# A change to a kernel

A Trainium2 kernel in raw Bass. Each change is traced through the code before it is run; then its result is given, and at the end why.

## The inputs

From the reference program:

~~~python
D_MODEL = 2048
BATCH = 1
SEQ = 512
DEPTH = 1
DEC_BATCH = 8
DEC_SEQ = 1
PAST_LEN = 4096
PAGE_SIZE = 128
D_HG = D_MODEL // 2
D_NSA = D_MODEL - D_HG
HG_DK = 128
HG_DV = 128
HG_HEADS = D_HG // HG_DK
HG_CHUNK = 32
NSA_DH = 64
NSA_HEADS = D_NSA // NSA_DH
NSA_KV_HEADS = 4
NSA_GROUP = NSA_HEADS // NSA_KV_HEADS
KV_DIM = NSA_KV_HEADS * NSA_DH
CMP_L = 32
CMP_D = 16
CMP_R = CMP_L // CMP_D
CMP_HID = 2 * NSA_DH
SLC_L = 64
N_SEL = 16
WINDOW = 512
SLC_QBLK = 16
WIN_QBLK = 128
D_IN = 4 * D_HG + 2 * D_NSA + 6 * KV_DIM + 3 * NSA_HEADS
ALPHA = (2.0 * DEPTH) ** 0.25
BETA = (8.0 * DEPTH) ** -0.25
LN_EPS = 1e-5
RMS_EPS = 1e-6
FORCED_SCORE = 1e4
kernel_name = 'hymba_hgrn2_nsa_decode_step'
_drawn_inputs = setup_inputs
def setup_inputs(seed: int = 0) -> dict:
    key = jax.random.key(seed)
    ks = jax.random.split(key, 16)
    nrm = jax.random.normal
    f32 = jnp.float32
    n_pages = PAST_LEN // PAGE_SIZE
    n_pool = (DEC_BATCH * n_pages * 5) // 4
    win_buf = min(WINDOW, PAST_LEN)
    x_prompt = nrm(ks[0], (BATCH, SEQ, D_MODEL), f32)
    x_sample = nrm(ks[1], (DEC_BATCH, DEC_SEQ, D_MODEL), f32)
    cache_kv = nrm(ks[2], (DEPTH, n_pool, PAGE_SIZE, 4, NSA_KV_HEADS, NSA_DH), f32)
    cache_win = nrm(ks[3], (DEPTH, DEC_BATCH, win_buf, 2, NSA_KV_HEADS, NSA_DH), f32)
    state_hgrn = 0.5 * nrm(ks[4], (DEPTH, DEC_BATCH, HG_HEADS, HG_DK, HG_DV), f32)
    page_table = jax.random.permutation(ks[5], n_pool)[:DEC_BATCH * n_pages].reshape(DEC_BATCH, n_pages).astype(jnp.int32)
    w_in = nrm(ks[6], (DEPTH, D_MODEL, D_IN), f32) * D_MODEL ** -0.5
    hg_lb = nrm(ks[7], (DEPTH + 1, D_HG), f32)
    hg_norm_g = 1.0 + 0.02 * nrm(ks[8], (DEPTH, D_HG), f32)
    cmp_w1 = nrm(ks[9], (DEPTH, 2, CMP_L, NSA_DH, CMP_HID), f32) * (CMP_L * NSA_DH) ** -0.5
    cmp_w2 = nrm(ks[10], (DEPTH, 2, CMP_HID, NSA_DH), f32) * CMP_HID ** -0.5
    cmp_pe = 0.5 * nrm(ks[11], (DEPTH, 2, CMP_L, NSA_DH), f32)
    w_out = nrm(ks[12], (DEPTH, D_MODEL, D_MODEL), f32) * (BETA * D_MODEL ** -0.5)
    ln_g = 1.0 + 0.02 * nrm(ks[13], (DEPTH, D_MODEL), f32)
    ln_b = 0.02 * nrm(ks[14], (DEPTH, D_MODEL), f32)
    return {'x_prompt': x_prompt, 'x_sample': x_sample, 'cache_kv': cache_kv, 'cache_win': cache_win,
            'state_hgrn': state_hgrn, 'page_table': page_table, 'w_in': w_in, 'hg_lb': hg_lb,
            'hg_norm_g': hg_norm_g, 'cmp_w1': cmp_w1, 'cmp_w2': cmp_w2, 'cmp_pe': cmp_pe,
            'w_out': w_out, 'ln_g': ln_g, 'ln_b': ln_b}
def setup_inputs(seed=0):
    import zlib
    import numpy as np
    out = dict(_drawn_inputs(seed))
    spreads = {}
    factors = {'cache_kv': 7.487, 'hg_norm_g': 8.0, 'ln_g': 2.755, 'ln_b': 2.788}
    for name, (base, spread) in spreads.items():
        noise = np.random.default_rng([zlib.crc32(name.encode()), seed]).standard_normal(out[name].shape)
        drawn = base * np.exp(spread * noise) if base else spread * noise
        out[name] = jnp.asarray(drawn.astype(out[name].dtype))
    for name, factor in factors.items():
        out[name] = (out[name] * factor).astype(out[name].dtype)
    return out
~~~

## The kernel

This version passes the check below. Parts that the changes do not touch are left out, as marked.

~~~python
from contextlib import ExitStack
import numpy as np
import concourse.bass as bass
from concourse import mybir
F32 = mybir.dt.float32
I32 = mybir.dt.int32
U32 = mybir.dt.uint32
ALU = mybir.AluOpType
ACT = mybir.ActivationFunctionType
AX_X = mybir.AxisListType.X
P = 128
D = 2048
KT = D // P
SEQ = 512
NB = 8
T = SEQ + NB
TH = T // 2
NQT = SEQ // P
HG = 8
KVH, G, DH = 4, 4, 64
CL, CD = 32, 16
SL = 64
NSEL = 16
PAST, PAGE, NPAGE = 4096, 128, 32
NSUB = PAST // CD
# ... lines 26 to 28 left out
NBLK = PAST // SL
WIN = 512
LEVELS = (64, 32, 16, 8, 4, 2, 1)
# ... lines 32 to 37 left out
NQ, NKV, NG = 8, 12, 8
# ... lines 39 to 41 left out
C_ID, C_ONE, C_CAUS = 0, 128, 256
C_SLOT = 384
# ... lines 44 to 49 left out
C_EPS = C_OWN + 256
C_SUB = C_EPS + 2
# ... lines 52 to 89 left out
def _semaphores(nc, ctx, prefix=""):
    made = []
    def release():
        nc.clear_and_free_semaphores(made)
        nc.all_engine_barrier()
    def sem(name):
        made.append(nc.alloc_semaphore(prefix + name))
        return made[-1]
# ... lines 98 to 107 left out
def hgrn_phase(nc, io, keep):
    const, masks, oT = keep["const"], keep["masks"], keep["oT"]
    cst = lambda a, n: const[:, a:a + n]
    ident, ones = cst(C_ID, P), cst(C_ONE, P)
    with ExitStack() as ctx:
        sb = lambda name, shape, dt=F32: ctx.enter_context(nc.sbuf_tensor(name, shape, dt))
        ps = lambda name, shape: ctx.enter_context(nc.psum_tensor(name, shape, F32))
        sem = _semaphores(nc, ctx)
        xT, w = keep["xT"], keep["w"]
# ... lines 117 to 127 left out
        X = [sb(f"X{L}", [P, SEQ]) for L in LEVELS]
# ... lines 129 to 139 left out
        x_in, par_in, pgp_in = sem("x_in"), sem("par_in"), sem("pgp_in")
        w_in = [sem("w_in0"), sem("w_in1")]
        proj, evac = sem("proj"), sem("evac")
# ... lines 143 to 156 left out
        after = leads.after
# ... lines 158 to 162 left out
        def _(sp):
            sp.dma_start(lbin[:], io["hg_lb"]).then_inc(par_in, 16)
            sp.dma_start(normg[:], io["norm_g"]).then_inc(par_in, 16)
            sp.dma_start(const[:], io["const"]).then_inc(par_in, 16)
            sp.dma_start(masks[:], io["masks"]).then_inc(par_in, 16)
            sp.dma_start(w[0], io["w_in"][0]).then_inc(w_in[0], 16)
            for a in range(4):
                sp.dma_start(xT[:, 4 * a:4 * a + 4], io["xT"][:, 4 * a:4 * a + 4]).then_inc(x_in, 16)
            sp.dma_start(w[1], io["w_in"][1]).then_inc(w_in[1], 16)
            sp.dma_start(keep["pgp"][:], io["pages"].rearrange("o (c g) -> (o c) g", g=NPAGE // 2)).then_inc(pgp_in, 16)
# ... lines 173 to 205 left out
        def _(pe):
            def project(h, j, part):
# ... lines 208 to 216 left out
                if part == 1:
                    mm.then_inc(proj, 1)
            def turn_values(h):
# ... lines 220 to 227 left out
                nc.tensor.transpose(pO[0:NB, P:2 * P], hi[:, SEQ:T], ident).then_inc(s_t, 1)
# ... lines 229 to 273 left out
            def mean_squares(h):
# ... lines 275 to 277 left out
                nc.tensor.matmul(lev[:, 4, 0:NB], ones, sq[:, SEQ:T], start=True, stop=True).then_inc(ms, 1)
# ... lines 279 to 310 left out
        def _(act):
# ... lines 312 to 317 left out
            def first(h):
# ... lines 319 to 330 left out
                for n in range(7):
                    after(act, dlev, 7 * h + n + 1)
                    nc.scalar.activation(X[n][:], X[n][:], ACT.Exp).then_inc(elev, 1)
# ... lines 334 to 339 left out
            def norm(h):
                after(act, ms, h + 1)
                nc.scalar.activation(rs[:, 0:SEQ].rearrange("p (a b) -> p a b", a=4), lev[:, 0:4, :], ACT.Ln,
                                     scale=1.0 / P, bias=const[:, C_EPS:C_EPS + 1]).then_inc(lnm, 1)
                nc.scalar.activation(rs[:, SEQ:T], lev[:, 4, 0:NB], ACT.Ln,
                                     scale=1.0 / P, bias=const[:, C_EPS:C_EPS + 1]).then_inc(lnm, 1)
# ... lines 346 to 366 left out
        def _(v):
# ... lines 368 to 377 left out
            nc.vector.tensor_tensor(lbx[:, 0, :], lbx[:, 1, :], lbx[:, 2, :], ALU.add).then_inc(lb_r, 1)
# ... lines 379 to 384 left out
            def gates(h):
                nc.vector.tensor_copy(hp[:, 0:2].unsqueeze(2), lbx[:, 3:5, bass.ds(h, 1)])
                nc.vector.tensor_copy(hp[:, 2:3], normg[:, bass.ds(h, 1)]).then_inc(hp_ready, 1)
                after(v, exps, h + 1)
                after(v, hp_ready, h + 1)
                nc.vector.tensor_scalar(fT[:], en[:], hp[:, 1:2], hp[:, 0:1], ALU.mult, ALU.add).then_inc(fk1, 1)
                nc.vector.tensor_scalar(kT[:], ep[:], hp[:, 1:2], None, ALU.mult).then_inc(fk, 1)
                after(v, lf, h + 1)
                nc.vector.tensor_tensor_scan(A[:], masks[:, L_RST:L_RST + SEQ], logf[:], 0.0,
                                             ALU.mult, ALU.add).then_inc(scan, 1)
# ... lines 395 to 416 left out
            def decode_states(h):
# ... lines 418 to 425 left out
                nc.vector.tensor_tensor(Snew[:], Sold[:], spread(fT[:, SEQ:T], NB, P), ALU.mult).then_inc(sf, 1)
                after(v, sf, h + 1)
                after(v, outer, h + 1)
                nc.vector.tensor_tensor(Snew[:], Snew[:], lev[:], ALU.add).then_inc(snew, 1)
            def prompt_states(h):
# ... lines 431 to 433 left out
                for c in range(1, NQT):
                    after(v, st, 4 * h + c)
                    nc.vector.scalar_tensor_tensor(St[:, c, :], St[:, c - 1, :], EA[:, c * P + P - 1:c * P + P],
                                                   pM[:, c, :], ALU.mult, ALU.add).then_inc(st, 1)
            def level(h, c):
# ... lines 439 to 443 left out
                nc.vector.tensor_reduce(AT[:, c, :], M[:].rearrange("p n t -> p t n"), AX_X,
                                        ALU.add).then_inc(at, 1)
            def finish(h):
# ... lines 447 to 450 left out
                nc.vector.tensor_copy(osb[:, SEQ:T], pM[:, 0, 0:NB]).then_inc(o_e, 1)
# ... lines 452 to 469 left out
    def __init__(self, eng, sem, i, n, plain=None):
        self.eng, self.sem, self.start, self.n, self.k, self.plain = eng, sem, i * n, n, 0, plain
    def __call__(self, instruction, before_plain=False):
# ... lines 473 to 482 left out
def middle_phase(nc, io, keep):
    const, oT, gS, qS, ngS = (keep[n] for n in ("const", "oT", "gS", "qS", "ngS"))
    xT, w = keep["xT"], keep["w"]
    w1, w2p, w2v, hb = keep["w1"], keep["w2p"], keep["w2v"], keep["hb"]
    ident = const[:, C_ID:C_ID + P]
    STEPS, NU = 2 * G, 1 + 2 * NQT
    SLOTS, LAG_T, LAG_V = STEPS * NU + 3, 2, 3
    HEAD = NKV + 2
    order = [4 * HG + KV0 + s for s in range(NKV)] + [4 * HG + BG0, 4 * HG]
# ... lines 492 to 508 left out
    with ExitStack() as ctx:
        sb = lambda name, shape, dt=F32: ctx.enter_context(nc.sbuf_tensor(name, shape, dt))
        ps = lambda name, shape: ctx.enter_context(nc.psum_tensor(name, shape, F32))
        sem = _semaphores(nc, ctx, "m_")
# ... lines 513 to 517 left out
        q = [sb(f"mq{n}", [P, T]) for n in range(2)]
        ng = [sb(f"mng{n}", [P, T]) for n in range(2)]
        th = sb("th", [P, T])
        gN = sb("gN", [P, NQT, P])
        kcT, vc = sb("kcT_p", [P, 2, PCMP]), sb("vc_p", [32, KVH * DH])
# ... lines 523 to 532 left out
        bgT = flat[:, 2560:2560 + T]
        XT = flat[:, 0:2 * KVH * CD // 2 * PSUB].rearrange("p (a h j n) -> p a h j n", a=2, h=KVH, j=CD // 2)
        pj = ps("mpj", [P, 2, 512])
        pS = [ps(f"mpS{n}", [P, 2, 512]) for n in range(2)]
        pT, pO = ps("mpT", [P, 512]), ps("mpO", [P, 512])
        w_in, par_in, proj, evac = [sem("w_in0"), sem("w_in1")], sem("par_in"), sem("proj"), sem("evac")
        turned, copied, new_c, bg_s = sem("turned"), sem("copied"), sem("new_c"), sem("bg_s")
        rows_out, new_out = sem("rows_out"), sem("new_out")
        xc, w2z, w2s, bias, bias_r = sem("xc"), sem("w2z"), sem("w2s"), sem("bias"), sem("bias_r")
        hid, hsig, hs_r, kct, kc_r = sem("hid"), sem("hsig"), sem("hs_r"), sem("kct"), sem("kc_r")
        s_p, m_d, m_x, nm_r, p_e = sem("s_p"), sem("m_d"), sem("m_x"), sem("nm_r"), sem("p_e")
# ... lines 544 to 549 stand in the diff
                kind, hp = divmod(s, 2)
                return (Kr[:, (kind - 2) + hp, :] if kind in (2, 4) else
                        old[:, {0: 0, 1: 2, 3: 4, 5: 6}[kind] + hp, :])
            if s == NKV:
                return bgT
            for i in range(STEPS):
# ... lines 556 to 559 left out
        def bank(s):
            return pS[0] if s < HEAD and s % 2 else pj
        def before(s):
            return s - 2 if s <= HEAD else s - 1
        def unit(U):
            i, u = divmod(U, NU)
# ... lines 566 to 571 left out
        def _(sp):
# ... lines 573 to 575 left out
            def load(s):
                need(sp, proj, s - 1)
                sp.dma_start(w[s % 2], io["w_in"][order[s]]).then_inc(w_in[s % 2], 16)
            def rows(name, a, n):
                for c in range(NQT):
                    sp.dma_start(io[name][c * P:(c + 1) * P], NV[:, c, a:a + n]).then_inc(rows_out, 16)
            for s in range(2, len(order)):
                load(s)
                if s == 11:
                    sp.wait_ge(copied, 8)
                    rows("kv_prompt", 0, 1024)
                if s == 15:
                    sp.wait_ge(copied, 12)
                    rows("win_prompt", 1024, 512)
# ... lines 590 to 595 left out
        def _(pe):
            def project(s, a, b):
# ... lines 598 to 600 left out
                for k in range(a, b):
                    for n in range(2):
                        mm = nc.tensor.matmul(bank(s)[:, n, 0:TH], w[s % 2][:, k, :], xT[:, k, n * TH:(n + 1) * TH],
# ... lines 604 to 609 stand in the diff
                src, out = home(s), (pT, pO)[s % 2]
                for c in range(NQT):
                    mm = nc.tensor.transpose(out[:, c * P:(c + 1) * P], src[:, c * P:(c + 1) * P], ident)
                if s < NKV:
                    need(pe, new_c, s // 4)
                    mm = nc.tensor.transpose(pS[1][0:NB, 0, (s % 4) * P:(s % 4 + 1) * P], src[:, SEQ:T], ident)
# ... lines 616 to 621 stand in the diff
                                              start=(n == 0), stop=(n == CL // 2 - 1))
                mm.then_inc(bias, 1)
            def hidden(kind):
# ... lines 625 to 627 left out
                out = pS[1][:, 1, 0:256].rearrange("p (a h n) -> p a h n", a=2, h=KVH)
                for n in range(CL // 2):
                    r, jp = divmod(n, CD // 2)
# ... lines 631 to 633 left out
            def compressed():
                pe.wait_ge(hs_r, 2)
                pe.wait_ge(w2s, 2)
                out = pS[1][:, 1]
# ... lines 638 to 641 left out
                for h in range(KVH):
                    mm = nc.tensor.matmul(out[0:PCMP, 64 + h * DH:64 + (h + 1) * DH], hs[:, 1, h, :], w2v[:, 1, :],
                                          start=True, stop=True)
                mm.then_inc(kct, 1)
            def scores(U):
# ... lines 647 to 654 left out
                for qr in range(NQT) if br is None else (qt,):
                    for par in range(2):
                        rows = slice(par * DH, (par + 1) * DH)
# ... lines 658 to 664 left out
            def turn_weights(U, par):
# ... lines 666 to 674 left out
                if br is None:
                    for qr in range(NQT):
                        mm = nc.tensor.transpose(pT[0:PCMP, qr * P:(qr + 1) * P], cs[:, par, qr, 0:PCMP], ident)
                else:
                    for c in range(qt + 1):
                        mm = nc.tensor.transpose(pT[:, c * P:(c + 1) * P], Pb[U % 3][:, par, c * P:(c + 1) * P], ident)
                mm.then_inc(pt, 1)
            def values(U):
# ... lines 683 to 685 left out
                if br is None:
                    need(pe, fin, i)
                    for par in range(2):
                        h = 2 * hp + par
                        mm = nc.tensor.matmul(pO[par * DH:(par + 1) * DH, :], vc[0:PCMP, h * DH:(h + 1) * DH],
                                              PTc[0:PCMP, par, :], start=True, stop=False)
                else:
                    for c in range(NQT):
                        for par in range(2):
                            a = ((2 * br + 3) * 2 + hp) * P + par * DH
                            mm = nc.tensor.matmul(pO[par * DH:(par + 1) * DH, c * P:SEQ], NV[:, c, a:a + DH],
                                                  PT[:, br, par, 4 * c * P:(3 * c + 4) * P],
                                                  start=False, stop=(br == 1 and c == NQT - 1))
# ... lines 699 to 704 stand in the diff
                    biases()
                if s in (7, 8):
                    hidden(s - 7)
                if s == 10:
                    compressed()
                project(s, KT // 2, KT)
            for t in range(SLOTS):
                if t < STEPS * NU:
# ... lines 713 to 717 left out
                if 0 <= t - LAG_T < STEPS * NU:
# ... lines 719 to 721 left out
                if 0 <= t - LAG_T < STEPS * NU:
                    turn_weights(t - LAG_T, 1)
                U = t - LAG_V
                if 0 <= U < STEPS * NU and U % NU in (0, NQT, 2 * NQT):
                    values(U)
        @block.scalar
        def _(act):
            def empty(s):
                act.wait_ge(proj, s + 1)
                for i in range(2, STEPS):
                    if s == q_strip(i):
                        act.wait_ge(s_p, NU * (i - 1))
# ... lines 734 to 771 left out
            def bend(i):
                act.wait_ge(evac, ng_strip(i) + 1)
                need(act, ng_r, i)
                nc.scalar.activation(th[:], ng[i % 2][:], ACT.Tanh, scale=0.5).then_inc(th_r, 1)
# ... lines 776 to 781 left out
            for t in range(SLOTS):
# ... lines 783 to 787 left out
                if b == KT:
                    empty(s)
                    for i in range(STEPS):
# ... lines 791 to 793 left out
        def _(pool):
            for n in range(2 * KVH):
                par = n % 2
                pool.wait_ge(evac, n // 2 + 1)
                rows = (home(n // 2)[par * DH:(par + 1) * DH, 0:SEQ].rearrange("p (n j a) -> p a j n", j=CD // 2, a=2))
                for a in range(2):
                    nc.gpsimd.tensor_copy(XT[a * DH:(a + 1) * DH, n // KVH, n % KVH], rows[:, a]).then_inc(xc, 1)
# ... lines 801 to 804 left out
            for par in range(2):
                nc.gpsimd.tensor_copy(w2p[:, par, par * DH:(par + 1) * DH], w2v[:, 0, :]).then_inc(w2s, 1)
            def scale(U):
                i, hp, g, br, qt = unit(U)
                pool.wait_ge(rd_r, U + 1)
                for par in range(2):
                    if br is None:
                        nc.gpsimd.tensor_tensor(cs[:, par], cs[:, par],
                                                crd[:, par, :].unsqueeze(2).to_broadcast([P, NQT, 32]),
                                                ALU.mult).then_inc(sc_r, 1)
# ... lines 815 to 822 stand in the diff
            cm = keep["masks"][:, L_CM:L_CM + NQT * 32].rearrange("p (q n) -> p q n", q=NQT)
            V.tensor_scalar(cneg[:], cm, -NEG, NEG, ALU.mult, ALU.add).then_inc(cn, 1)
            V.memset(cs[:], 0.0).then_inc(cn, 1)
            def copy_rows(s):
# ... lines 827 to 829 left out
                if s % 4 == 3:
                    V.tensor_copy(kvn[:, (s - 3) * P:(s + 1) * P], pS[1][0:NB, 0, :]).then_inc(new_c, 1)
            def hidden():
                out = pS[1][:, 1, 0:256].rearrange("p (a h n) -> p a h n", a=2, h=KVH)
                v.wait_ge(bias_r, 1)
                for kind in range(2):
                    v.wait_ge(hsig, 2)
                    V.scalar_tensor_tensor(hs[:, kind], out[:, kind, :, 0:PCMP], hb[:, kind:kind + 1],
                                           sg[:, kind], ALU.add, ALU.mult).then_inc(hs_r, 1)
            def compressed():
                v.wait_ge(kct, 1)
                out = pS[1][:, 1]
                V.tensor_copy(kcT[:], out[:, 0:64].rearrange("p (a n) -> p a n", a=2)[:, :, 0:PCMP]).then_inc(kc_r, 1)
                V.tensor_copy(vc[0:PCMP, :], out[0:PCMP, 64:320]).then_inc(kc_r, 1)
            def top(U):
# ... lines 845 to 863 left out
                V.tensor_tensor(diag, diag, const[:, C_CAUS:C_CAUS + P].unsqueeze(1).to_broadcast([P, 2, P]),
                                ALU.add).then_inc(m_d, 1)
                v.wait_ge(m_d, U + 1)
                V.tensor_reduce(mx[b][:], pS[b][:, :, 0:n], AX_X, ALU.max).then_inc(m_x, 1)
                v.wait_ge(m_x, U + 1)
                V.tensor_scalar(nm[b][:], mx[b][:], -SCALE, None, ALU.mult).then_inc(nm_r, 1)
            def weigh(U):
# ... lines 871 to 873 left out
                if br is None:
# ... lines 875 to 878 left out
                    V.tensor_reduce(cden[:], cs[:].rearrange("p a q n -> p (a q) n")[:, :, 0:PCMP], AX_X,
                                    ALU.add).then_inc(c_w, 1)
# ... lines 881 to 900 left out
            def gate_path(i):
                v.wait_ge(th_r, i + 1)
                V.scalar_tensor_tensor(ng[i % 2][:], th[:], 1.0, ng[i % 2][:], ALU.add, ALU.mult).then_inc(ng_r, 1)
            def finish(i):
                v.wait_ge(pv, 3 * i + 3)
                v.wait_ge(ng_r, i + 1)
                V.tensor_scalar(ngS[:, i, :], ng[i % 2][:, SEQ:T], 0.5, None, ALU.mult)
                V.scalar_tensor_tensor(oT[:, HG + i, 0:SEQ], pO[:], 0.5, ng[i % 2][:, 0:SEQ], ALU.mult,
                                       ALU.mult).then_inc(fin, 1)
# ... lines 910 to 917 stand in the diff
                if s == 8:
                    hidden()
                if s == 10:
# ... lines 921 to 923 left out
            for t in range(SLOTS):
                if 0 <= t - 1 < STEPS * NU:
                    weigh(t - 1)
                if t < STEPS * NU:
                    top(t)
                    if t % NU == 0:
                        query_rows(t // NU)
                if 0 <= t - LAG_T < STEPS * NU:
                    empty_weights(t - LAG_T)
                i, u = divmod(t, NU)
# ... lines 934 to 937 left out
def decode_output_phase(nc, io, keep):
    const, oT, gS, qS, ngS = (keep[n] for n in ("const", "oT", "gS", "qS", "ngS"))
    w1, w2p, w2v, hb = (keep[n] for n in ("w1", "w2p", "w2v", "hb"))
    R = KVH * G
    NSLC = (NSEL - 1) * SL + 1
    NT = NSEL // 2
    HSUB, HP = NSUB // 2, NPAGE // 2
# ... lines 945 to 947 left out
    ident = const[:, C_ID:C_ID + P]
    cache = io["cache"]
    with ExitStack() as ctx:
# ... lines 951 to 957 stand in the diff
        kcT, vc = sb("kcT", [P, 2, NSUB]), sb("vc", [P, 2, KVH * DH])
        Kg, Vg = sb("Kg", [P, NT, KVH, DH]), sb("Vg", [P, NT, KVH, DH])
        Wt = sb("Wt", [P, WIN // P, 2 * KVH * DH])
        KgT = sb("KgT", [P, 2, NT * P])
        KwT = KgT[:, :, 0:WIN]
        qbd = [sb(f"qbd{n}", [P, 2, R]) for n in range(2)]
        pg, pw, pn = sb("pg", [R, NT * P]), sb("pw", [R, WIN]), sb("pn", [R, 260])
        PTc, PTg, PTw = sb("PTcd", [P, 2, R]), sb("PTg", [P, NT, R]), sb("PTw", [P, WIN // P, R])
        col = sb("col", [R, 16])
        acc, om = [sb(f"acc{n}", [R, KVH * DH]) for n in range(2)], sb("om", [R, KVH * DH])
# ... lines 968 to 982 stand in the diff
        pS = ps("dpS", [P, 1024])
        oh = pg[0:KVH].rearrange("p (s j) -> p s j", s=NSEL)
        wo = X[1], X[0]
        z = [XT[n // 2][:].rearrange("p j h n -> p (j h n)")[:, (n % 2) * D:(n % 2 + 1) * D] for n in range(NQT)]
        z.append(Kg[:].rearrange("p t h d -> p (t h d)"))
        gb = w1[:].rearrange("p k n e -> p k (n e)")
        yq = Vg[0:NB].rearrange("p t h d -> p (t h d)").rearrange("p (q n) -> p q n", q=NQ4)
        ys = KgT[0:NB, 0, 0:512]
# ... lines 991 to 998 stand in the diff
        tr, ev = [sem("tr0"), sem("tr1")], [sem("ev0"), sem("ev1")]
        hid, sgm, hs_r = ([sem(f"{n}{b}") for b in range(2)] for n in ("hid", "sgm", "hs"))
        k2, k2_e = sem("k2"), sem("k2_e")
# ... lines 1002 to 1009 left out
        mm_r, yp_r, yq_r, ys_r, add_r, adds_r = (sem(n) for n in ("mm", "yp", "yq", "ys", "add", "adds"))
        st_r, mv_r, ln_r, rs_r, cg_r, z_r = (sem(n) for n in ("st", "mv", "lnv", "rs", "cg", "z"))
        block = ctx.enter_context(nc.Block())
        PIECES = {
            (0, 3): "second", (1, 3): "second", (2, 3): "second", (3, 3): "second",
            (0, 4): "queries", (0, 5): "scores", (0, 8): "weights", (0, 10): "turned", (0, 11): "sums",
            (0, 12): "first", (0, 13): "values", (0, 14): "acc", (0, 15): "slots", (1, 0): "bases", (1, 1): "rows",
# ... lines 1017 to 1060 left out
        def _(sp):
            sp.dma_start(pages, io["pages"].to_broadcast([KVH, NB * NPAGE])).then_inc(pages_in, 16)
# ... lines 1063 to 1094 left out
            sp.dma_start(gb, io["ln"].unsqueeze(0).to_broadcast([P, 2, D])).then_inc(gb_in, 16)
# ... lines 1096 to 1099 left out
            sp.dma_start(z[NQT][0:NB], io["x"][SEQ:T]).then_inc(z_in, 16)
# ... lines 1101 to 1113 left out
        def _(pool):
            pairs = cache.rearrange("g r (s d) -> (g r s) d", d=2 * KVH * DH)
            heads = cache.rearrange("g r (s d) -> (g r s) d", d=DH)
# ... lines 1117 to 1120 left out
            nc.gpsimd.memset(sc[:], FORCED).then_inc(init, 1)
            def rows(b, half):
                if b:
                    for u in (6, 7):
                        bank, k = place[(3 - 2 * half, b - 1, u)]
                        pool.wait_ge(tr[bank], k + 1)
                for r in range(CD):
                    pool.indirect_dma_start(
                        out=X[half][:, r, :], out_offset=None, in_=pairs,
                        in_offset=bass.IndirectOffsetOnAxis(ap=row[:, 2 * b + half, r:r + 1], axis=0),
                    ).then_inc(x_in[half], 16)
            def chosen(b, kind):
                tile = (Kg, Vg)[kind]
                for h in range(KVH):
                    for t in range(NT):
                        n = P if t < NT - 1 else SL
                        a = (kind * KVH + h) * NT + t
                        pool.indirect_dma_start(
# ... lines 1139 to 1146 stand in the diff
                    rows(p + 1, 1)
                if p:
                    pool.wait_ge(gi_r, p)
                    need(pool, ss, p - 1)
                    chosen(p - 1, 0)
                if p + 1 < NB:
                    rows(p + 1, 0)
# ... lines 1154 to 1157 left out
        def _(pe):
# ... lines 1159 to 1162 left out
            def turn(g, b, u):
                k, half = g % 2, half_of(g)
                a, hp, jg = u % 2, u // 2 % 2, u // 4
                if u == 0:
                    pe.wait_ge(x_in[half], 256 * b + 256)
                bank = free((g, b, u))
                for j in range(4):
                    mm = nc.tensor.transpose(tb[bank][:, j * P:(j + 1) * P],
                                             X[half][:, 2 * (4 * jg + j) + a, (2 * k + hp) * P:(2 * k + hp + 1) * P],
# ... lines 1172 to 1190 left out
            def output(i, k):
# ... lines 1192 to 1198 left out
                mm = nc.tensor.matmul(pH[i % 2][:], oT[:, k, t * P:(t + 1) * P], wo[c % 2][:, k, :],
                                      start=(k == 0), stop=(k == KT - 1))
                if k == KT - 1:
                    mm.then_inc(mm_r, 1)
            def output_rows(i):
# ... lines 1204 to 1206 left out
                for k in range(KT):
                    q = k % NQ4
                    mm = nc.tensor.matmul(pS[32 * q:32 * q + NB, 0:512], oT[:, k, SEQ:T], wo[n][:, k, :],
                                          start=(k < NQ4), stop=(k >= KT - NQ4))
                mm.then_inc(yp_r, 1)
            def second(which):
                g, b = which
# ... lines 1214 to 1221 stand in the diff
                            mm = nc.tensor.matmul(pK[:, hp * HSUB:(hp + 1) * HSUB], w2p[:, par, :],
                                                  hs[g % 2][:, 2 * hp + par, :], start=(par == 0), stop=(par == 1))
                else:
                    for h in range(KVH):
                        mm = nc.tensor.matmul(pK[:, h * DH:(h + 1) * DH], hs[g % 2][:, h, :], w2v[:, 1, :],
# ... lines 1227 to 1233 left out
            def scores(b):
                pe.wait_ge(k2_e, 4 * b + 4)
                pe.wait_ge(q_r, b + 1)
                scores_of(b, pK[:, 256:512], kcT, NCMP).then_inc(cs, 1)
            def turned(b):
                pe.wait_ge(pn_r, b + 1)
                bank = free(("turned", b))
                for nt in range(2):
                    n = min(P, NCMP - nt * P)
                    mm = nc.tensor.transpose(tb[bank][0:n, nt * R:(nt + 1) * R], pn[:, 1 + nt * P:1 + nt * P + n],
                                             ident[0:R, 0:R])
# ... lines 1245 to 1257 left out
            def rows(b):
                pe.wait_ge(rhs_r, b + 1)
                pe.wait_ge(acc_r, b + 1)
                for a in range(2):
                    mm = nc.tensor.matmul(pK[:, 256:256 + KVH * NT], const[0:KVH, C_HALF + a * P:C_HALF + (a + 1) * P],
                                          rhs[:, a].rearrange("p h t -> p (h t)"), start=(a == 0), stop=(a == 1))
                mm.then_inc(ix, 1)
# ... lines 1265 to 1280 left out
            def chosen_scores(b):
# ... lines 1282 to 1285 left out
                scores_of(b, pS, KgT, NSLC - 512, 512).then_inc(ss, 1)
# ... lines 1287 to 1293 left out
            def newest_scores(b):
# ... lines 1295 to 1297 left out
                scores_of(b, pS, KwT, WIN).then_inc(sw, 1)
# ... lines 1299 to 1314 left out
            def newest_turned(b):
                pe.wait_ge(e_w, b + 1)
                bank = free(("WTURNED", b))
                for t in range(WIN // P):
                    mm = nc.tensor.transpose(tb[bank][:, t * R:(t + 1) * R], pw[:, t * P:(t + 1) * P], ident[0:R, 0:R])
# ... lines 1320 to 1326 left out
            def done(b):
                pe.wait_ge(om_r, b + 1)
                bank = free(("DONE", b))
                for hp in range(2):
# ... lines 1331 to 1339 stand in the diff
            program(pe, {
                "product": product, "turn": turn, "end": lambda p, g: None, "second": second, "scores": scores,
                "turned": turned, "sums": sums, "values": values, "rows": rows,
# ... lines 1343 to 1347 left out
            for i in range(2 * NQT, 4 * NQT):
# ... lines 1349 to 1355 left out
                for k in range(KT):
                    output(i, k)
        def empty(eng, g, b, u):
# ... lines 1359 to 1365 left out
            if u < 2:
                need(eng, hid[g % 2], 2 * b + g // 2)
                if g >= 2:
                    rows = slice(n * DH, (n + 1) * DH)
                    copy(XT[g % 2][rows, :, :, HSUB:HSUB + 1], XT[g % 2][rows, :, :, 0:1]).then_inc(edge[n], 1)
# ... lines 1371 to 1398 left out
        def _(act):
# ... lines 1400 to 1425 left out
            def root(n, t, m):
                act.wait_ge(mv_r, n + 1)
                A(mv[0:m, t, 2:3], mv[0:m, t, 1:2], ACT.Ln, bias=const[0:m, C_EPS + 1:C_EPS + 2]).then_inc(ln_r, 1)
# ... lines 1429 to 1446 left out
        def _(v):
# ... lines 1448 to 1457 left out
            def second(which):
                g, b = which
                v.wait_ge(k2, 4 * b + g + 1)
                half = half_of(g)
                if g % 2 == 0:
                    V.tensor_copy(kcT[:, :, half * HSUB:(half + 1) * HSUB],
                                  pK[:, 0:2 * HSUB].rearrange("p (a n) -> p a n", a=2)).then_inc(k2_e, 1)
                else:
                    V.tensor_copy(vc[:, half, :], pK[:, 0:KVH * DH]).then_inc(k2_e, 1)
            def queries(b):
                for hp in range(2):
                    for par in range(2):
                        rows = slice(par * DH, (par + 1) * DH)
# ... lines 1471 to 1479 left out
            def weights(b):
# ... lines 1481 to 1486 left out
                V.tensor_tensor(i16[:].unsqueeze(2), i4[:].unsqueeze(2),
                                pn[:, 4:4 + 4 * NBLK].rearrange("p (j a) -> p j a", a=4)[:, :, 0:1],
                                ALU.add).then_inc(imp_r, 1)
# ... lines 1490 to 1496 left out
            def sums(b):
                c = chains["b", b]
                v.wait_ge(imp, b + 1)
                V.tensor_copy(sc[:, 1:NBLK - 1], pK[0:KVH, 1:NBLK - 1]).then_inc(sc_r, 1)
# ... lines 1501 to 1510 left out
            def weigh(b):
# ... lines 1512 to 1514 left out
                V.tensor_scalar(acc[b % 2][:], pK[0:R, 0:256], gS[:, 0, b:b + 1], None, ALU.mult).then_inc(acc_r, 1)
# ... lines 1516 to 1520 left out
            def bases(b):
# ... lines 1522 to 1524 left out
                for a in range(2):
                    half = base[:].rearrange("p (t a) -> p a t", a=2)[:, a:a + 1, :]
# ... lines 1527 to 1530 left out
            def rows(b):
                v.wait_ge(ix, b + 1)
                if b >= 2:
                    v.wait_ge(g_in[1], 512 * (b - 1))
                V.tensor_tensor(gi[b % 2][:].rearrange("p (a n) -> p a n", a=2),
                                pK[:, 256:256 + KVH * NT].unsqueeze(1).to_broadcast([P, 2, KVH * NT]),
                                const[:, C_ROW:C_ROW + 64].rearrange("p (a n) -> p a n", a=2),
                                ALU.add).then_inc(gi_r, 1)
# ... lines 1539 to 1569 left out
            def add_up(b):
# ... lines 1571 to 1575 left out
                V.tensor_tensor(om[:], om[:], const[0:R, C_OWN:C_OWN + 256], ALU.mult).then_inc(om_r, 1)
# ... lines 1577 to 1589 left out
            def join(t, c, m, y, added, n):
                part = z[t][0:m, c * 512:(c + 1) * 512]
                V.scalar_tensor_tensor(part, part, ALPHA, y, ALU.mult, ALU.add).then_inc(added, 1)
                v.wait_ge(added, n)
                V.bn_stats(stats[0:m, t, c, :], part).then_inc(st_r, 1)
            def add(i):
# ... lines 1596 to 1600 left out
            def add_rows(i):
# ... lines 1602 to 1605 left out
                V.tensor_reduce(ys, yq.rearrange("p q n -> p n q"), AX_X, ALU.add).then_inc(ys_r, 1)
                v.wait_ge(ys_r, i + 1)
                join(NQT, c, NB, ys, adds_r, i + 1)
            def norm(n, t, m):
# ... lines 1610 to 1616 left out
                V.scalar_tensor_tensor(z[t][0:m], z[t][0:m], mv[0:m, t, 3:4], gb[0:m, 1], ALU.mult,
                                       ALU.add).then_inc(z_r, 1)
            v.wait_ge(pages_in, 16)
            r3 = rb[:].rearrange("p b (g a) -> p (b g) a", a=2)
            for a in range(2):
# ... lines 1622 to 1635 stand in the diff
            program(v, {
                "product": lambda p, g, n: None, "turn": lambda g, b, u: empty(V, g, b, u), "end": end,
                "second": second, "queries": queries, "scores": scores, "weights": weights, "turned": turned,
                "sums": sums, "first": first, "values": values, "acc": weigh, "slots": slots, "bases": bases,
                "rows": rows, "SCORES": chosen_scores, "WSCORES": newest_scores, "TURNED": chosen_turned,
                "WTURNED": newest_turned, "GATES": gates, "SUM": add_up, "DONE": done, **key_pieces(V)})
            v.wait_ge(gb_in, 16)
            for i in range(2 * NQT, 3 * NQT):
                add(i)
            add_rows(0)
            for t in range(2):
                add(3 * NQT + t)
                norm(t, t, P)
            add_rows(1)
            add(3 * NQT + 2)
# ... lines 1651 to 1654 left out
            add(3 * NQT + 3)
            norm(4, 3, P)
def build(nc, io):
    with ExitStack() as ctx:
        def tile(stack, name, shape, dt=F32):
            keep[name] = stack.enter_context(nc.sbuf_tensor(name, shape, dt))
            return keep[name]
        keep = {}
        tile(ctx, "const", [P, C_N])
        tile(ctx, "oT", [P, KT, T])
        tile(ctx, "gS", [16, 3, NB])
        tile(ctx, "qS", [P, NQ, NB])
        tile(ctx, "ngS", [P, NG, NB])
        tile(ctx, "w1", [P, 2, CL // 2, 2 * DH])
        tile(ctx, "w2v", [P, 2, DH])
# ... lines 1670 to 1678 stand in the diff
            middle_phase(nc, io, keep)
        decode_output_phase(nc, io, keep)
def _columns():
    d = np.arange(P)
    hq0, hf0, hi0, hg0, nq0 = (n * HG * P for n in range(5))
    kv0 = nq0 + KVH * G * DH
    bg0 = kv0 + 6 * KVH * DH
    ng0 = bg0 + NW
    strips = [c + h * P + d for h in range(HG) for c in (hf0, hi0, hq0, hg0)]
    own = [((2 * hp + d // DH) * G + g) * DH + d % DH for hp in range(2) for g in range(G)]
# ... lines 1689 to 1693 left out
def kernel(x_prompt, x_sample, cache_kv, cache_win, state_hgrn, page_table, w_in, hg_lb, hg_norm_g,
# ... lines 1695 to 1700 left out
    wi = f(w_in)[0].reshape(KT, P, -1)
    wi = np.concatenate([wi, np.zeros((KT, P, 1), np.float32)], 2)
    ws = np.stack([wi[:, :, s].transpose(1, 0, 2) for s in strips])
    rows = np.concatenate([np.arange(HG * P)] + [HG * P + o for o in own])
# ... lines 1705 to 1730 left out
    io = {n: nc.dram_tensor("d_" + n, a.shape, mybir.dt.from_np(a.dtype), kind="ExternalInput").ap()
          for n, a in arrays.items()}
    io |= {n: nc.dram_tensor("d_" + n, s, F32, kind="ExternalOutput").ap() for n, s in outs.items()}
    io["new_rows"] = nc.dram_tensor("new_rows", (NB, 6 * KVH * DH), F32, kind="Internal").ap()
# ... lines 1735 to 1742 left out
~~~

## The check

Each version is built for the chip and then run in the instruction-level simulator with its race detector on. The run must end, and the outputs must be finite and agree with the reference within bounds. A version can fail by a data race, a semaphore race, a deadlock, NaN or inf, wrong values, a read of memory that it has not written, or a refusal by the build. The simulator fills memory that was never written with NaN and refuses most reads of bytes that still belong to an earlier tile.

## Change 1, to the kernel above

~~~diff
--- before.py
+++ after.py
@@ -544,6 +544,9 @@
         c_w, rd_a, rd_r, sc_r, pt = sem("c_w"), sem("rd_a"), sem("rd_r"), sem("sc_r"), sem("pt")
         pe_a, pe_v, pv, th_r, ng_r, fin = sem("pe_a"), sem("pe_v"), sem("pv"), sem("th_r"), sem("ng_r"), sem("fin")
         cn = sem("cn")
+        pag_w, pag_t, pag_f, row_r, x_read = sem("pag_w"), sem("pag_t"), sem("pag_f"), sem("row_r"), sem("x_read")
+        pagw, pagf = th[0:2 * NB, 0:P].rearrange("p (g s) -> p g s", g=NPAGE // 2), th[:, P:P + 2 * NB]
+        row, X1 = keep["row"], keep["X1"]
         block = ctx.enter_context(nc.Block())
         def home(s):
             if s < NKV:
@@ -604,6 +607,12 @@
                                               start=(k == 0), stop=(k == KT - 1))
                 if b == KT:
                     mm.then_inc(proj, 1)
+                elif s == len(order) - 1:
+                    mm.then_inc(x_read, 1)
+            def page_rows():
+                pe.wait_ge(pag_w, 1)
+                nc.tensor.transpose(pS[1][:, 1, 400:400 + 2 * NB], pagw.rearrange("p g s -> p (g s)"),
+                                    ident[0:2 * NB, 0:2 * NB]).then_inc(pag_t, 1)
             def turn(s):
                 pe.wait_ge(evac, s + 1)
                 need(pe, copied, s - 1)
@@ -616,6 +625,7 @@
                 mm.then_inc(turned, 1)
             def biases():
                 pe.wait_ge(par_in, 48)
+                pe.wait_ge(pag_f, 1)
                 for kind in range(2):
                     for n in range(CL // 2):
                         mm = nc.tensor.matmul(pS[1][:, 1, kind:kind + 1], w1[:, kind, n, :], pe_in[:, kind, n:n + 1],
@@ -699,6 +709,8 @@
                 mm.then_inc(pv, 1)
             for s in range(HEAD):
                 project(s, 0, KT // 2)
+                if s == 4:
+                    page_rows()
                 if s:
                     turn(s - 1)
                 if s == 5:
@@ -815,8 +827,22 @@
                     else:
                         p = Pb[U % 3][:, par, 0:(qt + 1) * P]
                         nc.gpsimd.tensor_scalar(p, p, rd[U % 4][:, par:par + 1], None, ALU.mult).then_inc(sc_r, 1)
+            pairs = io["cache"].rearrange("g r (s d) -> (g r s) d", d=2 * KVH * DH)
+            def page(r):
+                if r < CD - 1:
+                    pool.wait_ge(x_read, r + 1)
+                else:
+                    pool.wait_ge(proj, len(order))
+                pool.indirect_dma_start(
+                    out=X1[:, r, :], out_offset=None, in_=pairs,
+                    in_offset=bass.IndirectOffsetOnAxis(ap=row[:, 1, r:r + 1], axis=0)).then_inc(keep["x_in1"], 16)
+            pool.wait_ge(row_r, 1)
             for U in range(STEPS * NU):
                 scale(U)
+                u = U - (STEPS - 1) * NU
+                if 1 <= u:
+                    for r in range(2 * u - 2, 2 * u):
+                        page(r)
         @block.vector
         def _(v):
             V = nc.vector
@@ -910,8 +936,18 @@
             def query_rows(i):
                 v.wait_ge(evac, q_strip(i) + 1)
                 V.tensor_copy(qS[:, i, :], q[i % 2][:, SEQ:T])
+            V.tensor_copy(pagw, keep["pgp"][:].unsqueeze(2).to_broadcast(
+                [2 * NB, NPAGE // 2, P // (NPAGE // 2)])).then_inc(pag_w, 1)
             for s in range(NKV):
                 copy_rows(s)
+                if s == 2:
+                    v.wait_ge(pag_t, 1)
+                    V.tensor_scalar(pagf, pS[1][:, 1, 400:400 + 2 * NB], 2.0 * PAGE, const[:, C_SUB:C_SUB + 1],
+                                    ALU.mult, ALU.add).then_inc(pag_f, 1)
+                    v.wait_ge(pag_f, 1)
+                    V.scalar_tensor_tensor(row[:], const[:, C_SLOT:C_SLOT + CD].unsqueeze(1).to_broadcast(
+                        [P, 2 * NB, CD]), 2.0, pagf.unsqueeze(2).to_broadcast([P, 2 * NB, CD]), ALU.mult,
+                        ALU.add).then_inc(row_r, 1)
                 if s == 4:
                     v.wait_ge(bias, 1)
                     V.tensor_copy(hb[:], pS[1][:, 1, 0:2]).then_inc(bias_r, 1)
@@ -951,7 +987,7 @@
         sb = lambda name, shape, dt=F32: ctx.enter_context(nc.sbuf_tensor(name, shape, dt))
         ps = lambda name, shape: ctx.enter_context(nc.psum_tensor(name, shape, F32))
         sem = _semaphores(nc, ctx, "d_")
-        X = [sb(f"Xr{half}", [P, CD, 2 * KVH * DH]) for half in range(2)]
+        X = [sb("Xr0", [P, CD, 2 * KVH * DH]), keep["X1"]]
         XT = [sb(f"XT{n}", [P, CD // 2, KVH, HSUB + 1]) for n in range(2)]
         hs2 = sb("hs2", [P, 2, KVH, HSUB])
         hs = [hs2[:, n] for n in range(2)]
@@ -968,15 +1004,14 @@
         pc = om
         ohs = sb("ohs", [P, 2, G])
         i4, i16 = sb("i4", [R, NBLK]), sb("i16", [R, NBLK])
-        sc, sc2 = sb("sc", [KVH, NBLK]), sb("sc2", [KVH, NBLK])
+        sc, sc2 = sb("sc", [KVH, NBLK]), i4[0:KVH]
         top8, idx8 = sb("top8", [KVH, NSEL]), sb("idx8", [KVH, NSEL], U32)
         idxf, base = sb("idxf", [KVH, NSEL]), sb("base", [KVH, NSEL])
         rb = sb("rb", [KVH, NB, NBLK])
         rhs = sb("rhs", [KVH, 2, KVH, NT])
         gi = [sb(f"gi{n}", [P, 2 * KVH * NT], I32) for n in range(2)]
-        pagw, pagf = KgT[0:2 * NB, 0, 0:P].rearrange("p (g s) -> p g s", g=HP), sb("pagf", [P, 2 * NB])
-        row = sb("row", [P, 2 * NB, CD], I32)
-        pages = row[0:KVH].rearrange("p b r -> p (b r)")
+        row = keep["row"]
+        pages = pg[0:KVH, 0:NB * NPAGE].bitcast(I32)
         tb = [ps(f"dtb{n}", [P, 512]) for n in range(2)]
         pH = [ps(f"dpH{n}", [P, 512]) for n in range(2)]
         pK, pO = ps("dpK", [P, 512]), ps("dpO", [P, 512])
@@ -991,8 +1026,8 @@
         flat = hs2[:].rearrange("p a h n -> p (a h n)")
         stats = flat[:, 0:5 * NC * 6].rearrange("p (t c s) -> p t c s", t=5, c=NC)
         mv = flat[:, 128:148].rearrange("p (t s) -> p t s", t=5)
-        pages_in, pag_t, row_r, rb_r = sem("pages_in"), sem("pag_t"), sem("row_r"), sem("rb_r")
-        x_in = [sem("x_in0"), sem("x_in1")]
+        pages_in, rb_r = sem("pages_in"), sem("rb_r")
+        x_in = [sem("x_in0"), keep["x_in1"]]
         edge = [sem("edge0"), sem("edge1")]
         w_in, w_out, new_in = sem("w_in"), sem("w_out"), sem("new_in")
         g_in = [sem("g_in0"), sem("g_in1")]
@@ -1139,8 +1174,6 @@
                             out=tile[0:n, t, h, :], out_offset=None, in_=heads,
                             in_offset=bass.IndirectOffsetOnAxis(ap=gi[b % 2][0:n, a:a + 1], axis=0),
                         ).then_inc(g_in[kind], 16)
-            pool.wait_ge(row_r, 1)
-            rows(0, 1)
             rows(0, 0)
             for p in range(NB + 1):
                 if p + 1 < NB:
@@ -1214,8 +1247,6 @@
                 pe.wait_ge(hs_r[g % 2], 2 * b + g // 2 + 1)
                 need(pe, k2_e, 4 * b + g)
                 need(pe, gi_r, b)
-                if b == 0:
-                    pe.wait_ge(row_r, 1)
                 if g % 2 == 0:
                     for hp in range(2):
                         for par in range(2):
@@ -1331,9 +1362,6 @@
                     mm = nc.tensor.transpose(tb[bank][:, hp * R:(hp + 1) * R], om[:, hp * P:(hp + 1) * P],
                                              ident[0:R, 0:R])
                 mm.then_inc(tr[bank], 1)
-            pe.wait_ge(rb_r, 2)
-            nc.tensor.transpose(pK[:, 0:2 * NB], pagw.rearrange("p g s -> p (g s)"),
-                                ident[0:2 * NB, 0:2 * NB]).then_inc(pag_t, 1)
             pe.wait_ge(init, 6)
             for u in range(8):
                 turn(0, 0, u)
@@ -1622,14 +1650,6 @@
                 ins = V.tensor_scalar(r3[:, :, a:a + 1], pages.unsqueeze(2), float(PAGE), float(SL * a),
                                       ALU.mult, ALU.add)
             ins.then_inc(rb_r, 1)
-            V.tensor_copy(pagw, keep["pgp"][:].unsqueeze(2).to_broadcast([2 * NB, HP, P // HP])).then_inc(rb_r, 1)
-            v.wait_ge(pag_t, 1)
-            V.tensor_scalar(pagf[:], pK[:, 0:2 * NB], 2.0 * PAGE, const[:, C_SUB:C_SUB + 1], ALU.mult,
-                            ALU.add).then_inc(rb_r, 1)
-            v.wait_ge(rb_r, 3)
-            V.scalar_tensor_tensor(row[:], const[:, C_SLOT:C_SLOT + CD].unsqueeze(1).to_broadcast([P, 2 * NB, CD]), 2.0,
-                                   pagf[:].unsqueeze(2).to_broadcast([P, 2 * NB, CD]), ALU.mult,
-                                   ALU.add).then_inc(row_r, 1)
             v.wait_ge(init, 6)
             for u in range(8):
                 empty(V, 0, 0, u)
@@ -1670,9 +1690,14 @@
         tile(ctx, "w2p", [P, 2, P])
         tile(ctx, "hb", [P, 2])
         tile(ctx, "pgp", [2 * NB, NPAGE // 2], I32)
+        tile(ctx, "row", [P, 2 * NB, CD], I32)
+        tile(ctx, "xT", [P, KT, T])
+        keep["X1"] = keep["xT"][:].rearrange("p k t -> p (k t)")[:, 0:CD * 2 * KVH * DH].rearrange(
+            "p (r e) -> p r e", r=CD)
+        keep["x_in1"] = nc.alloc_semaphore("x_in1_kept")
+        ctx.callback(lambda: nc.clear_and_free_semaphores([keep["x_in1"]]))
         with ExitStack() as early:
             tile(early, "masks", [P, L_N])
-            xT = tile(early, "xT", [P, KT, T])
             strips = tile(early, "strips", [P, 2, KT, P])
             keep["w"] = [strips[:, n] for n in range(2)]
             hgrn_phase(nc, io, keep)
~~~

### Trace

1. Hunks in order.
 - Middle phase: five semaphores; `pagw`/`pagf` in `th`; `row`, `X1` from `keep`.
 - `project`: `x_read` increment for the last strip.
 - `page_rows`: transpose into `pS[1][:, 1, 400:416]`, called at s = 4.
 - `biases`: wait on `pag_f`.
 - Pool: `page(r)` gathers in the last step.
 - Vector: `pagw`, `pagf` and `row` computed early.
 - Decode: `X[1]` becomes `keep["X1"]`; `sc2` moves into `i4`; `pages` into `pg`; `pagf`, `pag_t`, `row_r` dropped; `x_in[1]` is the kept semaphore; `rows(0, 1)`, the page transpose and their waits are removed.
 - `build`: `row`, `xT` and the kept semaphore live in `ctx`.

2. `pagw`. The Vector copy reads `pgp`, loaded in the first phase under `pgp_in`. The line waiting for `pgp_in` is left out. The old decode reader also had no local wait, and `release` ends with `nc.all_engine_barrier()`. The copy writes `th[0:16, 0:128]`, all of what the transpose reads, and increments `pag_w`; PE waits for 1. The transpose has fp32 input [16, 128], a 16×16 identity and output [128, 16]: legal.

3. PSUM bank. `pS[1]` is [P, 2, 512], so index 1 is a whole bank. `bank(s)` returns only `pS[0]` or `pj`, and new-token transposes use index 0. Before s = 5 no printed PE line touches index 1 except `page_rows`. Vector reads it after `pag_t` and increments `pag_f` on that read. `biases` waits for `pag_f` before its first `start`, so neither the Trainium skill's PSUM collision rule nor its bank-wide bit clearing does harm here.

4. Can the early waits form a cycle? Vector waits for `pag_t` after `copy_rows(2)`. PE runs `turn(2)` at s = 3, then `project(3, 8, 16)`, `project(4, 0, 8)` and `page_rows`. `page_rows` stands before `turn(3)`, whose `need(pe, copied, s - 1)` wants later copies. Strip 4 uses `pj`, and `before(4)` is 2; its weights need `load(4)`, which needs `proj` of strip 2. None of these needs the copy of strip 3. `biases` at s = 5 needs `pag_f`, already issued by Vector before strip 3's copy. No cycle.

5. `pagf` and `row`. Vector waits for its own `pag_f` before the second instruction, the semaphore the Trainium skill requires for a same-engine read after write. `row` is [128, 16, 16], fully written. Does the Tanh write to `th` overtake these reads? `bend(0)` waits for `evac` of a gate strip outside the head, whose projection follows PE turns that need `copied` of strips past 2; those copies follow the `row` instruction on Vector's queue, which the skill calls strict FIFO. Ordered.

6. `X1` over `xT`. The flat tile has 16 × 520 = 8320 floats; `X1` uses 8192. Page r covers 512r to 512r+511.
 - r = 0: k = 0.
 - r = 1: 512–1023, k = 0 and 1.
 - r = 7: 3584–4095, k = 6 and 7.
 - r = 14: 7168–7679, k = 13 and 14.
 - r = 15: 7680–8191, k = 14 and 15.
 If each non-final call on the last strip takes one k in ascending order, `x_read >= r + 1` means k ≤ r was read; r = 15 waits for all of `proj`. Larger pieces would only make a satisfied wait safer against overwriting.

7. Does `x_read` reach 15? The increment is at function-body indentation, once per `project` call with `b != KT`. Sixteen calls of one k yield 15; eight calls of two would yield 7, and page 7 would wait for 8 for ever. The pieces are decided in lines 492 to 508, 713 to 717 and 719 to 721, all left out. The strips outside the head number 29 − 14 = 15, for q1..q7 and gates 0..7, so the last step may well hold only one gate strip, 16 k over 9 slots, or about two per slot. Pool issues two pages per unit for u = 1..8, which suits two pieces a slot. Printed lines show no wider piece, so this stays an open risk rather than a finding.

8. Does Pool's blocking starve PE? After `scale(63 + u)` Pool waits for 2u pieces, proj 29 at the end. PE needs the next scale at `turn_weights` two slots later (`LAG_T` = 2). With two pieces per slot from slot 63, slots up to 63 + u have issued 2u + 2 pieces, so PE gets there first. This rests on the same hidden plan.

9. Other accesses to `xT` and the target. Only projections read it after the first phase. The indirect offsets are `row[:, 1, r:r+1]`, equal to `row[:, 2 * 0 + 1, r:r+1]` in the removed `rows(0, 1)`. `pool.wait_ge(row_r, 1)` stands before the loop. `row` is not rewritten, since `pages` no longer aliases it.

10. Kept semaphore. Sixteen gathers of 16 give 256, and `turn` with b = 0 waits for 256. Later `rows(p + 1, 1)` adds 256 each and waits for bank turns first; the final count is 2048 for b = 7. `release` clears only `made`, so `keep["x_in1"]` keeps its count across the phase boundary. The callback clears it after the decode phase, whose release has its barrier.

11. Removed decode waits. `row_r` guarded `pK` against the page transpose, which is gone, and `row` against early gathers, now ordered by `pool.wait_ge(row_r, 1)` in the middle phase. The `rb_r` waits for 2 and 3 are removed with their increments; `rb` is written and consumed on Vector with many semaphore steps between. Whether a hidden line waits on a higher `rb_r` cannot be read; no printed line does.

12. Aliases. `pages` is 4 × 256 int32 at the start of `pg`, a 4096-byte row. The DMA writes it, and Vector reads it after `pages_in`. The printed later alias `oh` lies on slots work following that read; the memsets in lines 1117 to 1120 are not visible. `sc2` in `i4`: the `i16` addition reads `i4`, then `imp_r` leads to `imp` and `sums`, after which `sc2` can be used; the next `weights` follows on the sequence.

13. Space. Decode trades 32768 bytes of `Xr1` for 33280 of `xT`, +512, with `sc2` (256) and `pagf` (64) gone and `row` moved at 1024. Earlier phases gain 1024. Growth is small and the total cannot be formed. `wo = X[1], X[0]` indexes `[:, k, :]`, valid on the rearranged view.

14. The riskiest access is the gather into `X1` while PE still reads `xT`. `pool.wait_ge(x_read, r + 1)` and `pool.wait_ge(proj, len(order))` cover the exact k ranges. The remaining danger is a count of 15 not reached, a deadlock, depending on hidden pieces. No printed line fails, so a pass is expected.

Verdict before the run: it passes the check (chance of passing: 68 in 100).

### Result

The version passed the check.

## Why change 1 passed

A near version failed with a data race:

~~~text
PsumBankConflict: PSUM bank conflict (core 0): DVE READ(mpS1) and the earlier PE WRITE(mpS1) both use PSUM bank 5, partitions 0-31, and nothing orders them: the earlier instruction is PE instruction #1778 and engine DVE is only synchronized with PE instructions through #1777.
Prior Instruction I-1329 :  PE Matmult wait:S[m_pag_w]>=1 out=[dt.float32@mpS1_set+912:[[1024, 128], [1, 16]]] in=[dt.float32@const_set:[[1071, 16], [1, 16]], dt.float32@th_set:[[520, 16], [1, 128]]] start_tensor_calc=True stop_tensor_calc=True is_transpose=True tile_size=(32, 128) tile_position=(0, 0)  update:S[m_pag_t]++1
[cut]
~~~

From that version to this one:

~~~diff
--- before.py
+++ after.py
@@ -626,4 +626,5 @@
             def biases():
                 pe.wait_ge(par_in, 48)
+                pe.wait_ge(pag_f, 1)
                 for kind in range(2):
                     for n in range(CL // 2):
@@ -709,9 +710,10 @@
             for s in range(HEAD):
                 project(s, 0, KT // 2)
+                if s == 4:
+                    page_rows()
                 if s:
                     turn(s - 1)
                 if s == 5:
                     biases()
-                    page_rows()
                 if s in (7, 8):
                     hidden(s - 7)
@@ -939,5 +941,5 @@
             for s in range(NKV):
                 copy_rows(s)
-                if s == 5:
+                if s == 2:
                     v.wait_ge(pag_t, 1)
                     V.tensor_scalar(pagf, pS[1][:, 1, 400:400 + 2 * NB], 2.0 * PAGE, const[:, C_SUB:C_SUB + 1],
~~~

The place most easily broken is the bank behind `pS[1][:, 1]`, used for both the page transpose and the bias sums. PE writes the transpose at s = 4, Vector reads it after `v.wait_ge(pag_t, 1)` following `copy_rows(2)`, and that read increments `pag_f`. `pe.wait_ge(pag_f, 1)` in `biases` then holds PE until it is done. Vector's copy of `pS[1][:, 1, 0:2]` into `hb` waits for `bias`, after which no page transpose follows. Up to there the reads and writes in the bank alternate; its later uses, from `hidden` on, also depend on waits in lines left out.

In the near version `page_rows()` stood directly after `biases()`, and Vector read the pages only at s == 5. Its `hb` copy at s == 4 waited for `bias` alone, while PE could already be writing the transpose. The message names that write by its operands and `m_pag_w` (I-1329), bank 5, and says DVE is synchronized only through #1777, with #1778 the unordered write. The reader is cut off; it is likely the `hb` copy.

The deciding rule is in the message and in the Trainium skill's PSUM page: two engines may not use one bank and quadrant unordered, even at disjoint columns (0:2 against 400:416).

The gather into `X1` is held by the `x_read` and `proj` waits.

On a chip. No chip run of this version is shown, and a pass in the simulator leaves that open.

The trace in hindsight. The forecast was right. Step 3 decided it: it puts `page_rows` before `biases`, with `pag_f` between Vector's read and the first `start`. Step 4 is right that this order makes no cycle, but its clause that the `need(pe, copied, s - 1)` of `turn(3)` "wants later copies" is false: read as the step itself reads `need(sp, proj, s - 1)`, it asks for two copies, those of strips 0 and 1, which Vector makes before its wait for `pag_t`.

Step 8 is false at the last unit: "have issued 2u + 2 pieces" gives 18 at u = 8, but `KT` is 16, so a strip has at most 16 pieces of one k.

Steps 7, 8 and 14 rest on the piece plan, whose lines are left out. Since the run ended, `x_read` reached 15 and Pool's waits did not block PE. Steps 2, 11 and 12 leave doubts on hidden lines about `pgp_in`, `rb_r` and the memsets; the pass found no fault there in the simulator.

To carry over. When a small transpose is moved into a PSUM bank that another PE result uses, list every access of another engine to that bank, reads and writes, and check that each is ordered with each PE write to the same quadrant, even where the columns are disjoint.
